# A change to a kernel

A Trainium2 kernel in raw Bass. Each change is traced through the code before it is run; then its result is given, and at the end why.

## The inputs

From the reference program:

~~~python
D_MODEL = 2048
BATCH = 1
SEQ = 256
DEPTH = 1
DEC_BATCH = 8
DEC_SEQ = 16
PAST_LEN = 256
CHUNK = 64
D_POOL = D_MODEL // 4
POOL_WINDOWS = (2, 4, 8, 16)
N_POOL_GROUPS = len(POOL_WINDOWS)
POOL_GROUP = D_POOL // N_POOL_GROUPS
POOL_HIST = max(POOL_WINDOWS) - 1
D_ATTN = D_MODEL - D_POOL
HEAD_DIM = 64
V_DIM = 2 * HEAD_DIM
N_HEADS = D_ATTN // V_DIM
ROT_DIM = HEAD_DIM // 4
ROPE_THETA = 500000.0
Q_BLOCK = 128
D_IN = D_POOL + 3 * D_ATTN
PEER_HEADS = 8
N_KEYS = 128
N_EXPERTS = N_KEYS * N_KEYS
D_KEY = 256
D_HALF = D_KEY // 2
PEER_TOPK = 16
PEER_BLOCK = 128
EPS = 1e-6
kernel_name = "hybrid_pool_diffattn_peer_stream_step"
_drawn_inputs = setup_inputs
def setup_inputs(seed: int = 0) -> dict:
    key = jax.random.key(seed)
    ks = jax.random.split(key, 24)
    f32 = jnp.float32
    nrm = lambda k, shp: jax.random.normal(k, shp, f32)
    return {
        "x_prompt": nrm(ks[0], (BATCH, SEQ, D_MODEL)),
        "x_sample": nrm(ks[1], (DEC_BATCH, DEC_SEQ, D_MODEL)),
        "cache_k": nrm(ks[2], (DEPTH, DEC_BATCH, PAST_LEN, N_HEADS, 2, HEAD_DIM)),
        "cache_v": nrm(ks[3], (DEPTH, DEC_BATCH, PAST_LEN, N_HEADS, V_DIM)),
        "state_pool": nrm(ks[4], (DEPTH, DEC_BATCH, POOL_HIST, D_POOL)),
        "norm1_g": 1.0 + 0.02 * nrm(ks[5], (DEPTH, D_MODEL)),
        "w_in": nrm(ks[6], (DEPTH, D_MODEL, D_IN)) * D_MODEL ** -0.5,
        "w_pool": nrm(ks[7], (DEPTH, N_POOL_GROUPS, POOL_GROUP, POOL_GROUP)) * POOL_GROUP ** -0.5,
        "pool_scale": 1.0 + 0.02 * nrm(ks[8], (DEPTH, D_POOL)),
        "q_norm_g": 1.0 + 0.02 * nrm(ks[9], (DEPTH, HEAD_DIM)),
        "k_norm_g": 1.0 + 0.02 * nrm(ks[10], (DEPTH, HEAD_DIM)),
        "lambda_q1": 0.1 * nrm(ks[11], (DEPTH, HEAD_DIM)),
        "lambda_k1": 0.1 * nrm(ks[12], (DEPTH, HEAD_DIM)),
        "lambda_q2": 0.1 * nrm(ks[13], (DEPTH, HEAD_DIM)),
        "lambda_k2": 0.1 * nrm(ks[14], (DEPTH, HEAD_DIM)),
        "subln_g": 1.0 + 0.02 * nrm(ks[15], (DEPTH, V_DIM)),
        "w_out": nrm(ks[16], (DEPTH, D_MODEL, D_MODEL)) * D_MODEL ** -0.5,
        "norm2_g": 1.0 + 0.02 * nrm(ks[17], (DEPTH, D_MODEL)),
        "w_pq": nrm(ks[18], (DEPTH, D_MODEL, PEER_HEADS * D_KEY)) * D_MODEL ** -0.5,
        "sub_keys": nrm(ks[19], (DEPTH, 2, N_KEYS, D_HALF)) * D_HALF ** -0.5,
        "u_tab": nrm(ks[20], (DEPTH, N_EXPERTS, D_MODEL)) * D_MODEL ** -0.5,
        "v_tab": nrm(ks[21], (DEPTH, N_EXPERTS, D_MODEL)) * PEER_HEADS ** -0.5,
    }
def setup_inputs(seed=0):
    import zlib
    import numpy as np
    out = dict(_drawn_inputs(seed))
    spreads = {}
    factors = {'pool_scale': 50.08, 'q_norm_g': 2.983, 'subln_g': 36.058, 'norm2_g': 19.117}
    for name, (base, spread) in spreads.items():
        noise = np.random.default_rng([zlib.crc32(name.encode()), seed]).standard_normal(out[name].shape)
        drawn = base * np.exp(spread * noise) if base else spread * noise
        out[name] = __import__('jax').numpy.asarray(drawn.astype(out[name].dtype))
    for name, factor in factors.items():
        out[name] = (out[name] * factor).astype(out[name].dtype)
    return out
~~~

## The kernel

This version passes the check below. Parts that the changes do not touch are left out, as marked.

~~~python
import math
from contextlib import ExitStack
import numpy as np
import concourse.bass as bass
from concourse import mybir
P = 128
D = 2048
KC = D // P
SEQ, DEC_B, DEC_S, PAST = 256, 8, 16, 256
NT = (SEQ + DEC_B * DEC_S) // P
T = NT * P
DPOOL, DATT, HEADS, HD, VD = 512, 1536, 12, 64, 128
# ... lines 13 to 19 left out
QS = HD ** -0.5
NEG = -3.0e38
W = 512
KQ = 4
# ... lines 24 to 35 left out
TU = SEQ
# ... lines 37 to 57 left out
C_ID, C_IOTA, C_ROPE, C_PM, C_SM, C_SEL, C_CV, C_INV = 0, 128, 256, 304, 368, 608, 736, 738
C_AD = C_INV + 64
C_END = C_AD + 6
# ... lines 61 to 84 left out
def hybrid_layer(nc, I, O):
# ... lines 86 to 89 left out
    with ctx:
# ... lines 91 to 94 left out
        def at(name, kb, shape, dt=F32):
            return nc.alloc_sbuf_tensor_at(name, shape, dt, offset=base + int(kb * KB))
        xTh = at("xT_hi", 0, [P, KC, T], F32R)
        xTl = at("xT_lo", 24, [P, KC, T], F32R)
# ... lines 99 to 101 left out
        cst = at("cst", 96, [P, C_END])
        m0 = 96 + (C_END * 4) / KB
        prm = at("prm", m0, [P, 512])
        MX, WK = 101.5, 149.5
# ... lines 106 to 114 left out
        ssx = prm[:, 140:143]
        rtx = prm[:, 144:147]
        rrx = prm[:, 148:151]
        ss48 = prm[:, 152:200]
        rt48 = prm[:, 200:248]
        rr48 = prm[:, 248:296]
        so16 = prm[:, 296:312]
        ro16 = prm[:, 312:328]
        rn16 = prm[:, 328:344]
        pst = prm[:, 344:364].rearrange("p (s c) -> p s c", s=2)
        sst = prm[:, 364:370]
# ... lines 126 to 136 stand in the diff
        vc = at("v_cache", WK + 26, [P, 2, 2, GW])
        oall = at("o_all", WK + 34, [P, 16, P])
        sq = at("qk_squares", WK + 42, [P, 6 * GW])
        kTc = at("kT_cache", WK + 42, [P, 2, HG, PAST])
# ... lines 141 to 154 left out
        dT = at("pool_d", 14.25, [P, 4, T])
        ptok = at("pool_tok", 0, [P, NT, W])
        hist = at("pool_hist", WK + 42, [P, W])
        wpl = at("w_pool", WK + 44, [P, 4, P])
        hh = at("h", WK, [P, NT, D])
# ... lines 160 to 166 stand in the diff
        ti = at("top_index", WK + 51, [P, NT, 16, 16], U32)
        tf = at("top_index_f", WK + 54, [P, 16, 16])
        bv = at("best", WK + 55, [P, PH, 16])
        bi = at("best_index", WK + 40, [P, PH, 16], U32)
        bhl = at("best_hl", WK + 40.5, [P, 2, PH, 16], U32)
        bhf = at("best_hl_f", WK + 55.5, [P, 2, PH, 16])
# ... lines 173 to 176 left out
        aout = at("gelu_out", MX + 40, [P, 2, TU])
# ... lines 178 to 191 left out
        psum = ctx.enter_context(nc.psum_tensor("banks", [P, 8, 512], F32))
        bank = [psum[:, i, :] for i in range(8)]
        pS = [psum[:, 1:3, 0:P], psum[:, 1:3, P:3 * P]]
        Gd = nc.dram_tensor("g_dense", (P, P, TD), F32, kind="Internal").ap()
        Ad = nc.dram_tensor("a_dense", (P, P, TU), F32, kind="Internal").ap()
        names = {}
        def sem(n):
            names[n] = ctx.enter_context(nc.semaphore(n))
            return names[n]
        S_const, small_in = sem("s_const"), sem("small_in")
        x_in = [sem(f"x_in{i}") for i in range(NT)]
# ... lines 203 to 210 stand in the diff
        kv_stored = sem("kv_stored")
        sT, sTe = sem("s_T"), sem("s_Te")
        p_tr, p_qkT, p_S, p_mx, p_exp, p_W, p_WT, p_WTe, p_o, p_oe = (sem("p_" + x) for x in "tr qkT S mx exp W WT WTe o oe".split())
        kc_in = [sem("k_cache_in0"), sem("k_cache_in1")]
        vc_in = [sem("v_cache_in0"), sem("v_cache_in1")]
        s_q, s_kt, s_kTe, s_S, s_mx, s_exp, s_M, s_w, s_we, s_o, s_oe = (sem("s_" + x) for x in "q kt kTe S mx exp M w we o oe".split())
        o_sq, o_ss, o_rt, o_n, o_t, o_hi, o_lo = (sem("o_" + x) for x in "sq ss rt n t hi lo".split())
        pl_in, pl_zero, pl_tr, pl_up, pl_d, pl_mm, pl_hi, pl_lo = (sem("pl_" + x) for x in "in zero tr up d mm hi lo".split())
        pool_out = sem("pool_out")
        h_in, h_done = sem("h_in"), sem("h_done")
        key_in, key_tr, key_ev, qT_rdy, qT_ev, sc_rdy, sc_ev = (sem(x) for x in "key_in key_tr key_ev qT_rdy qT_ev sc_rdy sc_ev".split())
        best_rdy, best_exp, rt_ready = (sem(x) for x in "best_rdy best_exp rt_ready".split())
        g_zero, g_scat = sem("g_zeroed"), sem("g_scattered")
        u_in = [sem(f"u_in{i}") for i in range(UR)]
        u_turn, u_hi_done, u_lo_done, u_used, gelu_done = (sem(x) for x in "u_turn u_hi u_lo u_used gelu_done".split())
        a_store = [sem("a_store0"), sem("a_store1")]
        ag_in = [sem("ag_in0"), sem("ag_in1")]
        v_in = [sem(f"v_in{i}") for i in range(VS)]
        row_in = [sem(f"row_in{i}") for i in range(NVB)]
        row_used = sem("row_used")
        urow_in = [sem(f"urow_in{i}") for i in range(NUB)]
        dot_done, dot_gelu = sem("dot_done"), sem("dot_gelu")
        w_mult, wh_done, wl_done, z_done, acc_done, y_done = (sem(x) for x in "w_mult wh_done wl_done z_done acc_done y_done".split())
        y_out = sem("y_out")
        pool_passed = sem("pool_passed")
        ident = cst[:, C_ID:C_ID + P]
# ... lines 237 to 247 left out
        def _(sp):
            def load(n, slot, parts, free):
                sp.wait_ge(free[0], free[1])
                for dst, src in parts:
                    sp.dma_start(dst, src).then_inc(raw_ready[slot], 16)
            def weight_step(n, slot, w, kq, cols):
                load(n, slot, [(raw[:, slot, k * W:(k + 1) * W], w[(kq * KQ + k) * P:(kq * KQ + k + 1) * P, cols])
# ... lines 255 to 260 stand in the diff
                weight_step(BASE_POOL + kq, kq % 2, I["w_in"][0], kq, ds(0, W))
            for nb in range(4):
                for i, kq in enumerate(W_OUT_ORDER):
                    weight_step(nb * 4 + (BASE_WOUT + i), i % 2, I["w_out"][0], kq, slice(nb * W, (nb + 1) * W))
            with sp.Fori(0, 4) as nb:
                for kq in range(4):
                    weight_step(nb * 4 + (BASE_WPQ + kq), kq % 2, I["w_pq"][0], kq, ds(nb * W, W))
            def u_load(m, slot):
                sp.dma_start(rawu[slot], u_v[:, ds(m, 1), :].rearrange("p o d -> p (o d)")).then_inc(u_in[slot], 16)
            def u_next(m, slot):
                sp.wait_ge(u_turn, m * 2 + (2 - 2 * UR))
                u_load(m, slot)
            def store_gelu(m, k):
                sp.wait_ge(gelu_done, m + 3)
                sp.dma_start(Ad[ds(m, 1), :, :].rearrange("o p x -> (o p) x"), aout[:, k, :]).then_inc(a_store[k], 16)
            sp.wait_ge(split_used, BASE_WPQ + 2)
            u_load(2, 2)
            u_load(3, 3)
            for m in range(2):
                sp.wait_ge(lo_done, BASE_U + m + 1)
# ... lines 281 to 299 left out
            sp.wait_ge(dot_done, DOTS)
            sp.wait_ge(g_scat, 16 * N_SCATTER)
            v_routes(0, 0)
            sp.wait_ge(u_turn, 2 * (P - 4) + 2)
            v_weights(2, 2)
            sp.wait_ge(u_turn, 2 * (P - 3) + 2)
# ... lines 306 to 309 left out
            sp.wait_ge(a_store[0], 16 * 64)
            sp.wait_ge(a_store[1], 16 * 64)
            with sp.Fori(1, P // VS) as it:
                for par in range(2):
                    sp.wait_ge(w_mult, it * 2 + (par - 1))
                    v_routes(it * 2 + par, par)
                    for q in range(2):
                        s = 2 * par + q
                        sp.wait_ge(lo_done, it * VS + (s + BASE_V - 1))
                        v_weights(it * VS + s, s)
            sp.wait_ge(row_used, SLOTS)
            sp.dma_start(y_rows[NT - 1], hh[:, NT - 1, :]).then_inc(y_out, 16)
            for t in range(NT - 1):
                for half in range(2):
                    sp.wait_ge(y_done, 4 * t + 2 * half + 2)
                    cols = slice(half * 2 * W, (half + 1) * 2 * W)
                    sp.dma_start(y_rows[t][:, cols], hh[:, t, cols]).then_inc(y_out, 16)
            sp.wait_ge(y_out, 16 * (1 + 2 * (NT - 1)))
            sp.wait_ge(kv_stored, NG * 96)
# ... lines 329 to 334 stand in the diff
            pool.dma_start(subg, I["subln_g"].rearrange("o c -> c o")).then_inc(small_in, 16)
            for m, nme in enumerate(("lambda_q1", "lambda_k1", "lambda_q2", "lambda_k2")):
                pool.dma_start(lin[:, m * HD:(m + 1) * HD], I[nme].broadcast_to([P, HD])).then_inc(small_in, 16)
# ... lines 338 to 344 stand in the diff
                    kv = I["cache_k"][0, b].rearrange("(c p) h m e -> p c (h m e)", p=P)
                    pool.dma_start(kc[:, b % 2, :, :], kv[:, :, ds(g * GW, GW)]).then_inc(kc_in[b % 2], 16)
                k_load(0)
                for b in range(DEC_B):
# ... lines 349 to 354 left out
                    if b == 1:
                        loop_wait(qk_ready, g * 2 + 2)
                        loop_wait(proj_free, g * 9 + (3 + 9))
# ... lines 358 to 366 left out
            pool.wait_ge(proj_free, 3 + 30)
            pool.dma_start(O["pool_prompt"][0, 0], ptok[P - HIST:P, 1, :]).then_inc(pool_out, 16)
            for b in range(DEC_B):
                pool.dma_start(O["pool_sample"][0, b], ptok[16 * b + 1:16 * b + 16, 2, :]).then_inc(pool_out, 16)
# ... lines 371 to 413 left out
            pool.wait_ge(u_used, P)
# ... lines 415 to 417 left out
        def _(act):
            A = nc.scalar.activation
            for one in (p_oe, s_kTe, s_exp, s_we, s_oe):
# ... lines 421 to 459 stand in the diff
            with act.Fori(0, NG) as g:
                def evac_block(blk, tiles=range(NT)):
# ... lines 462 to 468 stand in the diff
                    if s in (4, 8):
                        evac_block(m)
                        act.wait_ge(proj_free, g * 9 + (3 + 3 * m + 3))
                        A(sq[:, m * 3 * GW:(m + 1) * 3 * GW], qk[:, m, :, :].rearrange("p b c -> p (b c)"), ACT.Square).then_inc(q_sq, 1)
                    if s in (5, 9):
                        act.wait_ge(q_ss, g * 2 + (m + 1))
                        A(rt48[:, 24 * m:24 * m + 24], ss48[:, 24 * m:24 * m + 24], ACT.Sqrt, scale=1.0 / HD, bias=epsv).then_inc(q_rt, 1)
                def p_evac(h):
                    act.wait_ge(p_tr, g * 4 + (h + 1))
                    A(qkT[:, h % 2, :], bank[0][:, :], ACT.Copy).then_inc(p_qkT, 1)
                def p_exps(m):
# ... lines 480 to 482 left out
                    for c in range(2):
                        last = A(pP[:, qt, c, 0:nk], pS[qt][:, c, :], ACT.Exp,
                                 scale=QS, bias=pst[:, qt, 2 + c:3 + c], accum_out=pst[:, qt, 4 + c:5 + c])
                    last.then_inc(p_exp, 1)
                def p_wev(m):
                    nkt = m % 2 + 1
                    act.wait_ge(p_WT, g * 8 + (m + 2))
                    A(WTp[:, 0:nkt, :].rearrange("p a b -> p (a b)"), bank[3][:, 0:nkt * P], ACT.Copy).then_inc(p_WTe, 1)
                def p_oev(m):
                    act.wait_ge(p_o, g * 8 + (m + 1))
                    A(oall[:, m, :], bank[3][:, 0:P], ACT.Copy).then_inc(p_oe, 1)
# ... lines 494 to 508 left out
                for b in range(DEC_B):
                    act.wait_ge(s_mx, g * 8 + (b + 1))
                    act.wait_ge(s_w, g * 8 + (b + 1))
                    A(Ps[:, :], bank[6][:, 0:384], ACT.Exp, scale=QS, bias=sst[:, 1:2],
                      accum_out=sst[:, 2:3]).then_inc(s_exp, 1)
# ... lines 514 to 529 left out
                    A(oall[:, 8 + b, :], bank[7][:, 0:P], ACT.Copy).then_inc(s_oe, 1)
                act.wait_ge(s_oe, g * 8 + 9)
                act.wait_ge(p_oe, g * 8 + 9)
                A(sq[:, 0:D], oall[:, :, :].rearrange("p a b -> p (a b)"), ACT.Square).then_inc(o_sq, 1)
                act.wait_ge(o_ss, g + 1)
                A(ro16, so16, ACT.Sqrt, scale=1.0 / VD, bias=epsv).then_inc(o_rt, 1)
                split_hi(g * 12 + 15, 1)
                for i in range(4):
                    act.wait_ge(o_t, g * 4 + (i + 1))
                    if i < 2:
                        A(mixTh[:, ds(g * 4 + (4 + 2 * i), 2), 0:SEQ], bank[3 + i][:, :].rearrange("p (h t) -> p h t", h=2),
                          ACT.Copy, scale=subg).then_inc(o_hi, 1)
# ... lines 542 to 549 left out
            split_hi(BASE_WOUT, 0)
            act.wait_ge(o_lo, 13)
            act.wait_ge(kv_stored, NG * 96)
            act.dma_start(hist[0:DEC_B * HIST, :], I["state_pool"][0].rearrange("b j c -> (b j) c")).then_inc(pl_in, 16)
# ... lines 554 to 560 stand in the diff
            split_hi(BASE_WOUT + 1, 1)
            act.wait_ge(pl_zero, 1)
            for gg in range(4):
                act.wait_ge(pl_tr, gg + 1)
                A(ub[:, gg, 16:272], bank[3 + gg][:, 0:256], ACT.Copy)
                A(ub[:, gg, 272:528].rearrange("p (b s) -> p b s", b=8)[:, :, 16:32],
                  bank[3 + gg][:, 256:384].rearrange("p (b s) -> p b s", b=8), ACT.Copy).then_inc(pl_up, 1)
            act.wait_ge(pl_tr, 5)
            for gg in range(4):
                last = A(ub[:, gg, 272:528].rearrange("p (b s) -> p b s", b=8)[:, :, 1:16],
                         bank[7][:, gg * 120:(gg + 1) * 120].rearrange("p (b s) -> p b s", b=8), ACT.Copy)
            last.then_inc(pl_up, 1)
            split_hi(BASE_WOUT + 2, 0)
            split_hi(BASE_WOUT + 3, 1)
            for gg in range(4):
                act.wait_ge(pl_mm, gg + 1)
# ... lines 577 to 591 stand in the diff
                        act.wait_ge(qT_rdy, nb * 3 + sub + 1)
                    else:
                        act.wait_ge(split_used, BASE_WPQ + nb * 4 + 3 + 3)
# ... lines 595 to 600 stand in the diff
                    score_evac(s // 4 - 1)
            def u_hi(m, k):
                for g in range(2):
                    act.wait_ge(u_turn, 2 * m + g + 1)
                    if m >= 2:
# ... lines 606 to 615 stand in the diff
            for m in range(P):
                if m + 1 < P:
                    u_hi(m + 1, (m + 1) % 2)
                else:
                    act.wait_ge(dot_done, DOTS)
                    A(adot[:, :], adot[:, :], ACT.Gelu_apprx_tanh).then_inc(dot_gelu, 1)
                if m and tile_part(m - 1) and tile_part(m - 1)[1] == 6:
                    act.wait_ge(best_rdy, tile_part(m - 1)[0] + 1)
                    A(bv[:, :, :], bv[:, :, :], ACT.Exp).then_inc(best_exp, 1)
                gelu(m, m % 2)
            def v_hi(m, s, sets):
                act.wait_ge(v_in[s], sets * 16 + 16)
                A(vH[s], vraw[s], ACT.Copy).then_inc(hi_done, 1)
            def w_hi(j, par):
                act.wait_ge(w_mult, j + 1)
                A(wth[:, par, :, :], wt[:, par, :, :], ACT.Copy).then_inc(wh_done, 1)
# ... lines 632 to 645 left out
        def _(dve):
            V = nc.vector
            def drain():
                dve.drain()
            def refined_rsqrt(r, root, total, tmp, n):
                V.reciprocal(r, root)
                V.tensor_scalar(total, total, 1.0 / n, EPS, ALU.mult, ALU.add)
                drain()
                V.tensor_tensor(tmp, r, r, ALU.mult)
                drain()
                V.tensor_tensor(tmp, tmp, total, ALU.mult)
                drain()
                V.tensor_scalar(tmp, tmp, -0.5, 1.5, ALU.mult, ALU.add)
                drain()
                V.tensor_tensor(r, r, tmp, ALU.mult)
                drain()
            dve.sem_inc(o_lo, 1)
            dve.sem_inc(lo_done, 2)
            V.memset(epsv, EPS).then_inc(z_done, 1)
# ... lines 665 to 700 stand in the diff
            V.tensor_tensor(lin[:, 256:384].rearrange("p (m e) -> p m e", m=2), lv[:, :, 0, :], lv[:, :, 1, :], ALU.mult)
            drain()
            V.tensor_reduce(lamin[:, 0:2], lin[:, 256:384].rearrange("p (m e) -> p m e", m=2), AX.X, ALU.add).then_inc(lam_a, 1)
            dve.wait_ge(lam_b, 1)
            V.tensor_tensor(lamv, lame[:, 0:1], lame[:, 1:2], ALU.subtract)
            drain()
            V.tensor_scalar(lamv, lamv, LAM_INIT, None, ALU.add)
            drain()
            V.tensor_scalar(cvt, cst[:, C_CV + 1:C_CV + 2], lamv, None, ALU.mult)
            drain()
            V.tensor_tensor(cvec, cst[:, C_CV:C_CV + 1], cvt, ALU.subtract)
            drain()
            with dve.Fori(0, NG) as g:
                rope = cst[:, C_ROPE:C_PM].rearrange("p (t c e) -> p t c e", t=NT, c=2)
                tmp = sq[:, 0:4 * 192].rearrange("p (k t h e) -> p k t h e", k=4, t=NT, h=8)
                for s in range(SPLIT, 12):
# ... lines 717 to 723 left out
                    elif s in (6, 10):
# ... lines 725 to 728 left out
                        drain()
# ... lines 730 to 827 left out
            src, w = ub, 1
            dsts = [sA, sB, sA, sB]
            for g in range(4):
                lo_c = 2 * w - 1
                V.tensor_tensor(dsts[g][:, g:4, lo_c:UP], src[:, g:4, lo_c:UP], src[:, g:4, lo_c - w:UP - w], ALU.add)
                drain()
                src, w = dsts[g], 2 * w
# ... lines 835 to 837 left out
            for g in range(4):
# ... lines 839 to 846 left out
                drain()
                V.tensor_tensor(dT[:, g, 0:16], dT[:, g, 0:16], ub[:, g, 16:32], ALU.subtract).then_inc(pl_d, 1)
            split_lo(BASE_WOUT + 3, 1)
            for gg in range(4):
                dve.wait_ge(pl_hi, gg + 1)
                V.scalar_tensor_tensor(out=mixTl[:, gg, :], in0=bank[3 + gg][:, 0:T], scalar=pscale[:, gg:gg + 1],
                                       in1=mixTh[:, gg, :].bitcast(F32), op0=ALU.mult, op1=ALU.subtract).then_inc(pl_lo, 1)
            def add_residual(nb, tiles=range(NT)):
                for t in tiles:
                    wait_block(dve, t, 10 + nb, BASE_WOUT + 4 * nb + 3)
                    hs = hh[:, t, nb * W:(nb + 1) * W]
                    V.tensor_tensor(hs, bank[t][:, :], hs, ALU.add).then_inc(h_done, 1)
            dve.wait_ge(h_in, 48)
            for s in range(4, 16):
# ... lines 861 to 867 stand in the diff
                for t in range(NT):
                    for i in range(4 * nb, 4 * nb + 4):
                        k = slice(0, 8) if step < 3 else slice(8, 16)
                        one = scores[:, t, i * P:(i + 1) * P]
                        if step in (0, 3):
                            V.max(tv[:, t, i, k], one)
                        elif step in (1, 4):
                            V.max_index(ti[:, t, i, k], tv[:, t, i, k], one)
                        else:
                            V.match_replace(one, tv[:, t, i, 0:8], one, NEG)
# ... lines 878 to 891 stand in the diff
                                    ringH[:, k, cols].bitcast(F32), ALU.subtract).then_inc(u_lo_done, 1)
            tvh = tv[:, :, :, :].rearrange("p t (h c) k -> p t h c k", c=2)
            tfh = tf[:, :, :].rearrange("p (h c) k -> p h c k", c=2)
# ... lines 895 to 903 left out
            def routing_part(t, j):
# ... lines 905 to 928 left out
                else:
# ... lines 930 to 932 left out
                    drain()
                    V.reciprocal(bst[:, 1, :], bst[:, 0, :])
                    drain()
# ... lines 936 to 943 left out
                    drain()
                    V.tensor_scalar(routeU[:, t:t + 1, 2, :].rearrange("p o x -> p (o x)"), place, cst[:, C_AD + NT + t:C_AD + NT + t + 1],
                                    cst[:, C_AD + t:C_AD + t + 1], ALU.mult, ALU.add).then_inc(rt_ready, 1)
                drain()
            def dot(i):
                dve.wait_ge(urow_in[i % NUB], 16 * (i // NUB + 1))
                row = urow[i % NUB]
                V.tensor_tensor_reduce(row[:, :], row[:, :], xrow[:, :], 1.0, 0.0, ALU.mult, ALU.add, adot[:, i:i + 1]).then_inc(dot_done, 1)
            sweep(3 * N_SWEEPS - 1)
            dots = 0
            for m in range(P):
# ... lines 955 to 957 left out
                if tile_part(m):
                    n, j = tile_part(m)
                    routing_part(TILE_ORDER[n], j)
# ... lines 961 to 966 stand in the diff
            def w_lo(j):
                dve.wait_ge(wh_done, j + 1)
                V.tensor_tensor(wtl[:, j % 2, :, :], wt[:, j % 2, :, :], wth[:, j % 2, :, :].bitcast(F32), ALU.subtract).then_inc(wl_done, 1)
            def add_row(k):
                if k == 0:
                    dve.wait_ge(dot_gelu, 1)
                    V.tensor_tensor(wval[:, :], adot[:, :], route[:, NT - 1, 0, :], ALU.mult)
                    drain()
# ... lines 975 to 978 left out
                V.scalar_tensor_tensor(out=acc, in0=vrow[k % NVB][:, :], scalar=wval[:, k:k + 1], in1=acc,
                                       op0=ALU.mult, op1=ALU.add).then_inc(row_used, 1)
# ... lines 981 to 983 left out
            for m in range(P):
                dve.wait_ge(hi_done, BASE_V + m + 1)
                V.tensor_tensor(vL[m % VS], vraw[m % VS], vH[m % VS].bitcast(F32), ALU.subtract).then_inc(lo_done, 1)
# ... lines 987 to 1000 left out
        def _(pe):
            MM, TR = nc.tensor.matmul, nc.tensor.transpose
            for one in (p_WT, s_S, s_w):
                pe.sem_inc(one, 1)
            pe.sem_inc(split_used, 2)
# ... lines 1006 to 1028 stand in the diff
                if begin:
                    pe.wait_ge(*free(t))
# ... lines 1031 to 1036 stand in the diff
                    last.then_inc(split_used, 1)
                elif end:
                    last.then_inc(proj_ready, 1)
# ... lines 1040 to 1049 stand in the diff
                for s in range(AHEAD, 12):
                    for t in range(NT - 1 if s == 11 else NT):
                        w_in_tile(s, t)
                def p_trans(h):
# ... lines 1054 to 1155 left out
            def w_out_tile(i, t):
                nb, pos = divmod(i, 4)
# ... lines 1158 to 1175 left out
            for gg in range(4):
                pe.wait_ge(pl_d, gg + 1)
                MM(bank[3 + gg][:, 0:T], wpl[:, gg, :], dT[:, gg, :], start=True, stop=True).then_inc(pl_mm, 1)
            w_out_tile(2, 2)
            pe.wait_ge(pl_lo, 4)
# ... lines 1181 to 1194 stand in the diff
                    for sub in range(4):
# ... lines 1196 to 1217 stand in the diff
            def u_turns(n, it, slot, g):
                pe.wait_ge(u_in[slot], it * 16 + 16)
                pe.wait_ge(u_lo_done, n * 2 + (g - 1))
                for i in range(8):
                    b = 8 * g + i
                    last = TR(bank[2 + b // 4][:, b % 4 * P:(b % 4 + 1) * P], rawu[slot][:, b * P:(b + 1) * P], ident)
                last.then_inc(u_turn, 1)
            def u_step(m, it, q, turns=True):
                pe.wait_ge(gelu_done, m + 1)
                for b in range(KC):
                    if turns and b in (2, 8):
                        u_turns(m + 1, it + (q + 1) // UR, (q + 1) % UR, b // 8)
                    if b % 8 == 0:
                        pe.wait_ge(u_lo_done, m * 2 + (b // 8 + 1))
                    c = slice(b * P, (b + 1) * P)
                    k = q % 2
                    last = three(bank[k][:, 0:TU], ringH[:, k, c], ringL[:, k, c], xTh[:, b, 0:TU], xTl[:, b, 0:TU], b == 0, b == KC - 1)
                last.then_inc(u_used, 1)
            pe.wait_ge(sc_ev, 4 * NT)
# ... lines 1237 to 1294 left out
~~~

## The check

Each version is built for the chip and then run in the instruction-level simulator with its race detector on. The run must end, and the outputs must be finite and agree with the reference within bounds. A version can fail by a data race, a semaphore race, a deadlock, NaN or inf, wrong values, a read of memory that it has not written, or a refusal by the build. The simulator fills memory that was never written with NaN and refuses most reads of bytes that still belong to an earlier tile.

## Change 1, to the kernel above

~~~diff
--- before.py
+++ after.py
@@ -126,11 +126,12 @@
         lamin = prm[:, 370:374]
         epsv = prm[:, 374:375]
         nwt = prm[:, 376:424]
+        gT = prm[:, 440:472]
         lin = at("lambda_in", MX + 6, [P, 384])
         xin = at("x_tiles", WK, [P, NT, D])
         gbc = at("norm_gain", WK + 24, [P, D])
         junk = at("squares", WK + 32, [P, D])
-        xs = at("x_normed", WK + 40, [P, 2, D])
+        grow = at("gain_rows", WK + 40, [P, P])
         qk = at("qk", WK, [P, 2, NT, GW])
         vs = at("v_new", WK + 12, [P, NT, GW])
         kc = at("k_cache", WK + 18, [P, 2, 2, GW])
@@ -160,7 +161,10 @@
         scores = at("scores", MX, [P, NT, D])
         qTk = at("qT_keys", WK + 32, [P, 4, T])
         keyT = at("keysT", WK + 38, [P, 2, P])
-        keyr = at("keys_raw", WK + 39, [P, 2, P])
+        keyr = at("keys_raw", WK + 42, [P, 2, P])
+        ones = at("ones", WK + 40, [P, P])
+        diag = at("root_diag", WK + 40.5, [P, 2, P])
+        rootB = at("roots", WK + 56.5, [P, SEQ])
         cand = at("cand", WK + 32, [P, PH, 256])
         eqb = at("eq", WK + 40, [P, PH, TOPK, TOPK])
         tv = at("top_values", WK + 48, [P, NT, 16, 16])
@@ -203,8 +207,9 @@
         g_in1, g_in2 = sem("gain1_in"), sem("gain2_in")
         raw_ready = [sem("raw_ready0"), sem("raw_ready1")]
         hi_done, lo_done, split_used = sem("hi_done"), sem("lo_done"), sem("split_used")
-        n_rt, xs_ready, tr_ready, tr_hi, tr_free = (sem(x) for x in ("n_rt", "xs_ready", "tr_ready", "tr_hi", "tr_free"))
-        n_sq = sem("n_sq")
+        n_sq, n_rt, n_ready, tr_ready, tr_hi, tr_free = (sem(x) for x in "n_sq n_rt n_ready tr_ready tr_hi tr_free".split())
+        gain_turn, gain_ev = sem("gain_turned"), sem("gain_ready")
+        dg_ready, root_bc, root_ev, u_scaled = (sem(x) for x in "dg_ready root_bc root_ev u_scaled".split())
         lam_a, lam_b, lam_c = sem("lam_sums"), sem("lam_exp"), sem("lam_ready")
         proj_ready, proj_free = sem("proj_ready"), sem("proj_free")
         q_sq, q_ss, q_rt, qk_ready = sem("q_sq"), sem("q_ss"), sem("q_rt"), sem("qk_ready")
@@ -255,6 +260,8 @@
                                for k in range(KQ)], (lo_done, n + 1))
             with sp.Fori(0, NG) as g:
                 for s in range(12):
+                    if s == 1:
+                        sp.wait_ge(x_in[NT - 1], 16)
                     blk, kq = divmod(s, 4)
                     weight_step(g * 12 + s, s % 2, I["w_in"][0], kq, ds(g * GW + DPOOL + blk * DATT, W))
             for kq in range(4):
@@ -329,6 +336,9 @@
             sp.wait_ge(pool_out, 16 * 9)
         @block.gpsimd
         def _(pool):
+            xp = [I["x_prompt"][0, 0:P, :], I["x_prompt"][0, P:2 * P, :], I["x_sample"].rearrange("b s d -> (b s) d")]
+            for t in range(NT):
+                pool.dma_start(xin[:, t, :], xp[t]).then_inc(x_in[t], 16)
             for m, nme in enumerate(("q_norm_g", "k_norm_g")):
                 pool.dma_start(gqk[:, m, :], I[nme].broadcast_to([P, HD])).then_inc(small_in, 16)
             pool.dma_start(pscale, I["pool_scale"][0].rearrange("(g c) -> c g", c=P)).then_inc(small_in, 16)
@@ -338,7 +348,8 @@
             def loop_wait(sem, value, signal=pool_passed):
                 pool.wait_ge(sem, value)
                 pool.sem_inc(signal, 1)
-            pool.wait_ge(tr_free, 12)
+            pool.wait_ge(tr_free, KC)
+            pool.wait_ge(n_sq, NT)
             with pool.Fori(0, NG) as g:
                 def k_load(b):
                     loop_wait(s_kt, g * 8 + (b + 1))
@@ -421,39 +432,35 @@
                 act.sem_inc(one, 1)
             act.sem_inc(gelu_done, 2)
             xp = [I["x_prompt"][0, 0:P, :], I["x_prompt"][0, P:2 * P, :], I["x_sample"].rearrange("b s d -> (b s) d")]
-            act.dma_start(xin[:, 0, :], xp[0]).then_inc(x_in[0], 16)
             act.dma_start(cst[:, :], I["cst"]).then_inc(S_const, 16)
-            act.dma_start(gbc[:, :], I["norm1_g"].broadcast_to([P, D])).then_inc(g_in1, 16)
-            for t in range(1, NT):
-                act.dma_start(xin[:, t, :], xp[t]).then_inc(x_in[t], 16)
+            act.dma_start(grow[0:KC, :], I["norm1_g"].rearrange("o (k c) -> (o k) c", c=P)).then_inc(g_in1, 16)
+            act.dma_start(grow[KC:2 * KC, :], I["norm2_g"].rearrange("o (k c) -> (o k) c", c=P)).then_inc(g_in1, 16)
             def split_hi(n, slot, src=None):
                 if src is None:
                     act.wait_ge(raw_ready[slot], n * 32 + (64 - 32 * (slot % 2)))
                 act.wait_ge(split_used, n + 1)
                 A(ringH[:, slot, :], raw[:, slot, :], ACT.Copy).then_inc(hi_done, 1)
-            def norm_part(p, src, ready):
-                def root(t):
-                    act.wait_ge(*ready(t))
-                    A(junk[:, :], src[:, t, :], ACT.Square, accum_out=ssx[:, t:t + 1]).then_inc(n_sq, 1)
-                    act.wait_ge(n_sq, p * 3 + t + 1)
-                    A(rtx[:, t:t + 1], ssx[:, t:t + 1], ACT.Sqrt, scale=1.0 / D, bias=epsv).then_inc(n_rt, 1)
-                def hi(t):
-                    for q in range(4):
-                        n = p * 12 + t * 4 + q
-                        act.wait_ge(tr_ready, n + 1)
-                        A(xTh[:, 4 * q:4 * q + 4, t * P:(t + 1) * P],
-                          bank[3 + q][:, :].rearrange("p (k t) -> p k t", k=4), ACT.Copy).then_inc(tr_hi, 1)
-                root(0)
-                root(1)
-                root(2)
-                hi(0)
-                hi(1)
-                hi(2)
-            act.wait_ge(S_const, 16)
+            def x_hi(p, k):
+                act.wait_ge(tr_ready, p * KC + k + 1)
+                A(xTh[:, k, :], bank[4 + k % 4][:, 0:T], ACT.Copy, scale=gT[:, p * KC + k:p * KC + k + 1]).then_inc(tr_hi, 1)
+            def square(p, t, src):
+                A(junk[:, :], src[:, t, :], ACT.Square, accum_out=ssx[:, t:t + 1]).then_inc(n_sq, 1)
+                act.wait_ge(n_sq, p * NT + t + 1)
+            def roots():
+                A(rtx, ssx, ACT.Sqrt, scale=1.0 / D, bias=epsv).then_inc(n_rt, 1)
             act.wait_ge(z_done, 1)
-            norm_part(0, xin, lambda t: (x_in[t], 16))
+            split_hi(0, 0)
+            act.wait_ge(gain_turn, 1)
+            A(gT, bank[3][:, 0:2 * KC], ACT.Copy).then_inc(gain_ev, 1)
+            act.wait_ge(gain_ev, 1)
             for s in range(SPLIT):
-                split_hi(s, s % 2)
+                if s:
+                    split_hi(s, s % 2)
+                for k in range(4 * s, 4 * s + 4):
+                    x_hi(0, k)
+                if s < NT:
+                    square(0, s, xin)
+            roots()
             act.wait_ge(small_in, 16 * 8)
             act.wait_ge(lam_a, 1)
             A(lame, lamin[:, 0:2], ACT.Exp).then_inc(lam_b, 1)
@@ -462,7 +469,8 @@
                     dst = qk[:, blk, :, :] if blk < 2 else vs[:, :, :]
                     for t in tiles:
                         wait_block(act, t, g * 3 + blk, g * 12 + (4 * blk + 3))
-                        A(dst[:, t, :], bank[t][:, :], ACT.Copy).then_inc(proj_free, 1)
+                        act.wait_ge(n_ready, 1)
+                        A(dst[:, t, :], bank[t][:, :], ACT.Copy, scale=rrx[:, t:t + 1]).then_inc(proj_free, 1)
                 for s in range(SPLIT, 12):
                     split_hi(g * 12 + s, s % 2)
                     m = s // 4 - 1
@@ -554,7 +562,7 @@
             act.dma_start(wpl[:, :, :], I["w_pool"][0].rearrange("g c d -> c g d")).then_inc(pl_in, 16)
             for t in range(NT):
                 wait_block(act, t, 9, BASE_POOL + 3)
-                A(ptok[:, t, :], bank[t][:, :], ACT.Copy).then_inc(proj_free, 1)
+                A(ptok[:, t, :], bank[t][:, :], ACT.Copy, scale=rrx[:, t:t + 1]).then_inc(proj_free, 1)
             for t in range(NT):
                 act.dma_start(hh[:, t, :], xp[t]).then_inc(h_in, 16)
             act.dma_start(gbc[:, :], I["norm2_g"].broadcast_to([P, D])).then_inc(g_in2, 16)
@@ -577,15 +585,15 @@
                 A(mixTh[:, gg, :], bank[3 + gg][:, 0:T], ACT.Copy, scale=pscale[:, gg:gg + 1]).then_inc(pl_hi, 1)
             for s in range(4, 16):
                 split_hi(BASE_WOUT + s, s % 2)
-            act.wait_ge(pool_out, 16 * 9)
-            norm_part(1, hh, lambda t: (h_done, 10 + t))
-            act.dma_start(keyr[:, :, :], I["sub_keys"][0].rearrange("c k d -> k c d")).then_inc(key_in, 16)
-            act.wait_ge(key_tr, 1)
-            A(keyT[:, :, :].rearrange("p c k -> p (c k)"), bank[7][:, 0:256], ACT.Copy).then_inc(key_ev, 1)
+                if s in (6, 10, 14):
+                    act.wait_ge(pool_out, 16 * 9)
+                    for k in range(s - 6, s - 2):
+                        x_hi(1, k)
             def score_evac(nb):
                 for t in range(NT):
                     act.wait_ge(sc_rdy, nb * 3 + t + 1)
-                    A(scores[:, t, nb * W:(nb + 1) * W], bank[4 + t][:, :], ACT.Copy).then_inc(sc_ev, 1)
+                    act.wait_ge(n_ready, 2)
+                    A(scores[:, t, nb * W:(nb + 1) * W], bank[4 + t][:, :], ACT.Copy, scale=rrx[:, t:t + 1]).then_inc(sc_ev, 1)
             def q_evac(nb):
                 for sub in range(4):
                     if sub < 3:
@@ -595,6 +603,22 @@
                     A(qTk[:, sub, :], bank[sub][:, 0:T], ACT.Copy).then_inc(qT_ev, 1)
             for s in range(16):
                 split_hi(BASE_WPQ + s, s % 2)
+                if s == 0:
+                    act.dma_start(keyr[:, :, :], I["sub_keys"][0].rearrange("c k d -> k c d")).then_inc(key_in, 16)
+                    for t in range(NT):
+                        act.wait_ge(h_done, 10 + t)
+                        square(1, t, hh)
+                    roots()
+                if s == 1:
+                    for k in range(12, KC):
+                        x_hi(1, k)
+                if s == 3:
+                    act.wait_ge(key_tr, 1)
+                    A(keyT[:, :, :].rearrange("p c k -> p (c k)"), bank[7][:, 0:256], ACT.Copy).then_inc(key_ev, 1)
+                if s == 4:
+                    act.wait_ge(root_bc, 1)
+                    act.wait_ge(g_zero, 16 * (P // 8))
+                    A(rootB[:, :], bank[7][:, 256:512], ACT.Copy).then_inc(root_ev, 1)
                 if s % 4 == 0 and s:
                     q_evac(s // 4 - 1)
                 if s % 4 == 1 and s > 1:
@@ -606,10 +630,8 @@
                         act.wait_ge(u_used, m - 1)
                     A(ringH[:, k, g * 2 * W:(g + 1) * 2 * W], psum[:, 2 + 2 * g:4 + 2 * g, :], ACT.Copy).then_inc(u_hi_done, 1)
             def gelu(m, k):
-                act.wait_ge(u_used, m + 1)
-                if m >= 2:
-                    act.wait_ge(a_store[k], 16 * (m // 2))
-                A(aout[:, k, :], bank[k][:, 0:TU], ACT.Gelu_apprx_tanh).then_inc(gelu_done, 1)
+                act.wait_ge(u_scaled, m + 1)
+                A(aout[:, k, :], aout[:, k, :], ACT.Gelu_apprx_tanh).then_inc(gelu_done, 1)
             q_evac(3)
             score_evac(3)
             u_hi(0, 0)
@@ -665,36 +687,22 @@
             def split_lo(n, slot):
                 dve.wait_ge(hi_done, n + 1)
                 V.tensor_tensor(ringL[:, slot, :], raw[:, slot, :], ringH[:, slot, :].bitcast(F32), ALU.subtract).then_inc(lo_done, 1)
-            def norm_part(p, src, gain, before=lambda t: None):
-                def scaled(t):
-                    dve.wait_ge(n_rt, p * 3 + t + 1)
-                    refined_rsqrt(rrx[:, t:t + 1], rtx[:, t:t + 1], ssx[:, t:t + 1], nwt[:, 0:1], D)
-                    if t == 0:
-                        dve.wait_ge(*gain)
-                    if t == 2:
-                        dve.wait_ge(tr_ready, p * 12 + 4)
-                    V.scalar_tensor_tensor(out=xs[:, t % 2, :], in0=src[:, t, :], scalar=rrx[:, t:t + 1], in1=gbc[:, :],
-                                           op0=ALU.mult, op1=ALU.mult).then_inc(xs_ready, 1)
-                def lo(t):
-                    for q in range(4):
-                        n = p * 12 + t * 4 + q
-                        dve.wait_ge(tr_hi, n + 1)
-                        V.tensor_tensor(xTl[:, 4 * q:4 * q + 4, t * P:(t + 1) * P],
-                                        bank[3 + q][:, :].rearrange("p (k t) -> p k t", k=4),
-                                        xTh[:, 4 * q:4 * q + 4, t * P:(t + 1) * P].bitcast(F32), ALU.subtract).then_inc(tr_free, 1)
-                before(0)
-                scaled(0)
-                before(1)
-                before(2)
-                scaled(1)
-                lo(0)
-                scaled(2)
-                lo(1)
-                lo(2)
-            norm_part(0, xin, (g_in1, 16))
-            dve.wait_ge(tr_free, 12)
+            def x_lo(p, k):
+                dve.wait_ge(tr_hi, p * KC + k + 1)
+                V.scalar_tensor_tensor(out=xTl[:, k, :], in0=bank[4 + k % 4][:, 0:T], scalar=gT[:, p * KC + k:p * KC + k + 1],
+                                       in1=xTh[:, k, :].bitcast(F32), op0=ALU.mult, op1=ALU.subtract).then_inc(tr_free, 1)
+            def row_roots(p):
+                dve.wait_ge(n_rt, p + 1)
+                refined_rsqrt(rrx, rtx, ssx, nwt[:, 0:NT], D)
+                dve.drain().then_inc(n_ready, 1)
+            split_lo(0, 0)
+            dve.wait_ge(gain_ev, 1)
             for s in range(SPLIT):
-                split_lo(s, s % 2)
+                if s:
+                    split_lo(s, s % 2)
+                for k in range(4 * s, 4 * s + 4):
+                    x_lo(0, k)
+            row_roots(0)
             dve.wait_ge(S_const, 16)
             dve.wait_ge(small_in, 16 * 8)
             lv = lin[:, 0:4 * HD].rearrange("p (m c e) -> p m c e", m=2, c=2)
@@ -861,7 +869,9 @@
                 split_lo(BASE_WOUT + s, s % 2)
                 if s % 4 == 0:
                     add_residual(s // 4 - 1)
-            norm_part(1, hh, (g_in2, 16), lambda t: add_residual(3, (t,)))
+                if s in (6, 10, 14):
+                    for k in range(s - 6, s - 2):
+                        x_lo(1, k)
             def sweep(n):
                 nb, step = divmod(n, N_SWEEPS)
                 dve.wait_ge(sc_ev, 3 * nb + 3)
@@ -878,14 +888,34 @@
                 drain()
             for s in range(16):
                 split_lo(BASE_WPQ + s, s % 2)
+                if s == 0:
+                    add_residual(3)
+                    V.memset(ones[:, :], 1.0)
+                if s == 1:
+                    for k in range(12, KC):
+                        x_lo(1, k)
+                    row_roots(1)
+                    for t in range(2):
+                        last = V.tensor_scalar(diag[:, t, :], ident, rrx[:, t:t + 1], None, ALU.mult)
+                    last.then_inc(dg_ready, 1)
                 if s == 2:
+                    dve.wait_ge(g_in2, 16)
                     V.scalar_tensor_tensor(out=xrow[:, :], in0=hh[:, NT - 1, :], scalar=rrx[:, NT - 1:NT], in1=gbc[:, :],
                                            op0=ALU.mult, op1=ALU.mult)
                     drain()
                 for n in SWEEPS_AT.get(s, ()):
                     sweep(n)
+            def scaled(m, k):
+                dve.wait_ge(u_used, m + 1)
+                if m >= 2:
+                    dve.wait_ge(a_store[k], 16 * (m // 2))
+                if m == 0:
+                    dve.wait_ge(root_ev, 1)
+                V.tensor_tensor(aout[:, k, :], bank[k][:, 0:TU], rootB[:, :], ALU.mult).then_inc(u_scaled, 1)
             def u_lo(m, k):
                 for g in range(2):
+                    if g == 1 and m >= 2:
+                        scaled(m - 2, k)
                     cols = slice(g * 2 * W, (g + 1) * 2 * W)
                     dve.wait_ge(u_hi_done, 2 * m + g + 1)
                     V.tensor_tensor(ringL[:, k, cols], psum[:, 2 + 2 * g:4 + 2 * g, :].rearrange("p b x -> p (b x)"),
@@ -961,6 +991,8 @@
                 while dots < dots_after(m):
                     dot(dots)
                     dots += 1
+            scaled(P - 2, 0)
+            scaled(P - 1, 1)
             def w_product(j):
                 dve.wait_ge(ag_in[j % 2], 32 * (j // 2 + 1))
                 V.tensor_tensor(wt[:, j % 2, :, :], at_[:, j % 2, :, :], gt[:, j % 2, :, :], ALU.mult).then_inc(w_mult, 1)
@@ -1006,23 +1038,19 @@
             pe.sem_inc(s_o, 2)
             pe.sem_inc(s_kt, 2)
             pe.wait_ge(S_const, 16)
-            def norm_part(p):
+            def x_turn(p, k, t):
+                src = xin if p == 0 else hh
+                return TR(bank[4 + k % 4][:, t * P:(t + 1) * P], src[:, t, k * P:(k + 1) * P], ident)
+            def next_turn(p, k):
+                pe.wait_ge(tr_free, p * KC + k - 3)
                 for t in range(NT):
-                    pe.wait_ge(xs_ready, p * 3 + t + 1)
-                    for q in range(4):
-                        n = p * 12 + t * 4 + q
-                        if n >= 4:
-                            pe.wait_ge(tr_free, n - 3)
-                        for i in range(4):
-                            k = 4 * q + i
-                            last = TR(bank[3 + q][:, i * P:(i + 1) * P], xs[:, t % 2, k * P:(k + 1) * P], ident)
-                        last.then_inc(tr_ready, 1)
-                pe.wait_ge(tr_free, p * 12 + 12)
+                    last = x_turn(p, k, t)
+                last.then_inc(tr_ready, 1)
             def three(out, h1, l1, h2, l2, first, last):
                 MM(out, h1, h2, start=first, stop=False)
                 MM(out, h1, l2, start=False, stop=False)
                 return MM(out, l1, h2, start=False, stop=last)
-            def weight_tile(n, slot, kq, t, xh, xl, free, order=(0, 1, 2, 3)):
+            def weight_tile(n, slot, kq, t, xh, xl, free, order=(0, 1, 2, 3), turned=None):
                 if t == 0:
                     pe.wait_ge(lo_done, n + 3)
                 begin, end = kq == order[0], kq == order[3]
@@ -1031,6 +1059,8 @@
                 for k in range(KQ):
                     c = slice(k * W, (k + 1) * W)
                     ts = slice(t * P, (t + 1) * P)
+                    if turned is not None and t == 0:
+                        pe.wait_ge(tr_free, turned + k + 1)
                     last = three(bank[t][:, :], xh[:, kq * KQ + k, ts], xl[:, kq * KQ + k, ts],
                                  ringH[:, slot, c], ringL[:, slot, c], begin and k == 0, end and k == KQ - 1)
                 if t == NT - 1:
@@ -1040,10 +1070,21 @@
             def weight_step(n, slot, kq, xh, xl, free):
                 for t in range(NT):
                     weight_tile(n, slot, kq, t, xh, xl, free)
-            norm_part(0)
+            pe.wait_ge(g_in1, 32)
+            TR(bank[3][:, 0:2 * KC], grow[0:2 * KC, :], cst[0:2 * KC, C_ID:C_ID + 2 * KC]).then_inc(gain_turn, 1)
+            for t in range(NT):
+                pe.wait_ge(x_in[t], 16)
+                for k in range(4):
+                    last = x_turn(0, k, t)
+                    if t == NT - 1:
+                        last.then_inc(tr_ready, 1)
             pe.sem_inc(proj_free, 3)
             for s in range(AHEAD):
-                weight_step(s, s % 2, s, xTh, xTl, lambda t: (proj_free, t + 1))
+                for t in range(NT):
+                    weight_tile(s, s % 2, s, t, xTh, xTl, lambda t: (proj_free, t + 1), turned=4 * s)
+                    for k in range(4 * s + 4 + 2 * t, 4 * s + 6 + 2 * t) if t < 2 else ():
+                        next_turn(0, k)
+            pe.wait_ge(tr_free, KC)
             with pe.Fori(0, NG) as g:
                 def w_in_tile(s, t):
                     weight_tile(g * 12 + s, s % 2, s % 4, t, xTh, xTl, lambda t: (proj_free, g * 9 + (s // 4 * 3 + t + 1)))
@@ -1181,14 +1222,13 @@
             for i in range(3, 16):
                 for t in range(NT):
                     w_out_tile(i, t)
-            norm_part(1)
-            pe.wait_ge(key_in, 16)
-            for c in range(2):
-                last = TR(bank[7][:, c * P:(c + 1) * P], keyr[:, c, :], ident)
-            last.then_inc(key_tr, 1)
-            pe.wait_ge(key_ev, 1)
+                if i in (5, 9, 13):
+                    pe.wait_ge(h_done, (i - 5) // 4 * NT + NT)
+                    for k in range(i - 5, i - 1):
+                        next_turn(1, k)
             def key_scores(nb):
                 pe.wait_ge(qT_ev, nb * 4 + 4)
+                pe.wait_ge(key_ev, 1)
                 if nb:
                     pe.wait_ge(sc_ev, nb * 3)
                 for t in range(NT):
@@ -1196,22 +1236,40 @@
                         last = MM(bank[4 + t][:, sub * P:(sub + 1) * P], qTk[:, sub, t * P:(t + 1) * P], keyT[:, sub % 2, :],
                                   start=True, stop=True)
                     last.then_inc(sc_rdy, 1)
-            pe.wait_ge(h_done, 12)
             for nb in range(4):
                 for kq in range(4):
                     n = BASE_WPQ + nb * 4 + kq
                     pe.wait_ge(lo_done, n + 3)
-                    for sub in range(4):
+                    if nb == 0:
+                        pe.wait_ge(tr_free, KC + KQ * kq + KQ)
+                    subs = (3, 0, 1, 2) if nb == 0 and kq == 0 else (0, 1, 2, 3)
+                    for sub in subs:
                         if kq == 0 and nb:
                             pe.wait_ge(qT_ev, (nb - 1) * 4 + sub + 1)
+                        elif kq == 0 and sub < NT:
+                            pe.wait_ge(h_done, 10 + sub)
                         for k in range(KQ):
                             c = slice(k * W + sub * P, k * W + (sub + 1) * P)
                             last = three(bank[sub][:, 0:T], ringH[:, kq % 2, c], ringL[:, kq % 2, c],
                                          xTh[:, kq * KQ + k, :], xTl[:, kq * KQ + k, :], kq == 0 and k == 0, kq == 3 and k == KQ - 1)
-                        if sub == 3:
+                        if sub == subs[3]:
                             last.then_inc(split_used, 1)
                         elif kq == 3:
                             last.then_inc(qT_rdy, 1)
+                    if nb == 0 and kq == 0:
+                        for k in range(12, KC):
+                            next_turn(1, k)
+                    if nb == 0 and kq == 1:
+                        pe.wait_ge(key_in, 16)
+                        pe.wait_ge(tr_free, 2 * KC)
+                        for c in range(2):
+                            last = TR(bank[7][:, c * P:(c + 1) * P], keyr[:, c, :], ident)
+                        last.then_inc(key_tr, 1)
+                    if nb == 0 and kq == 2:
+                        pe.wait_ge(dg_ready, 1)
+                        for t in range(2):
+                            last = MM(bank[7][:, 256 + t * P:256 + (t + 1) * P], ones[:, :], diag[:, t, :], start=True, stop=True)
+                        last.then_inc(root_bc, 1)
                     if kq == 0 and nb:
                         key_scores(nb - 1)
             key_scores(3)
~~~

### Trace

1. The hunks in order.
- Buffers: `gT` takes prm columns 440:472. `grow` (WK+40) replaces `xs`. `keyr` moves to WK+42. `ones`, `diag` and `rootB` are new, at WK+40, WK+40.5 and WK+56.5.
- Semaphores: `xs_ready` goes. `n_ready`, `gain_turn`, `gain_ev`, `dg_ready`, `root_bc`, `root_ev` and `u_scaled` come.
- SP: a wait on x_in[2] at s == 1.
- Pool: it loads x, and waits `tr_free` KC and `n_sq` NT.
- ACT: gain rows, `x_hi`, `square`, `roots`; scaled evacuations by `rrx`; second-norm pieces inside the w_out and w_pq loops; `gelu` now works in place on `aout` after `u_scaled`.
- DVE: `x_lo`, `row_roots`, `diag`, and `scaled`, called from `u_lo` and twice after the loop.
- PE: raw x transposes into banks 4..7, a gain transpose into bank 3, keys and root broadcast in bank 7.

2. Gain path. PE waits `g_in1` 32, two DMAs of 16, and reads `grow[0:2 * KC, :]`, 32 rows, all written. The identity slice is 32x32 and the output is bank 3, columns 0:32. ACT copies it to `gT` and waits `gain_ev`; DVE waits `gain_ev` too. Every byte read has been written.

3. First norm on PE. x_turn for k = 0..3 over t = 0..2 gives four `tr_ready` at t == 2. Trip s = 0 does next_turn 4..7 (`tr_free` 1..4), s = 1 does 8..11, s = 2 does 12..15. AHEAD is left out; 3 fits the ranges exactly, and 4 would index k = 16. ACT at s = 0: `split_hi(0, 0)`, x_hi 0..3; DVE does x_lo 0..3, so `tr_free` is 4 and PE step 0 runs. Then `split_hi(2, 0)` needs `split_used` 3, given by PE step 0, which needs nothing later. No cycle appears here.

4. Does `square` read xin before it is loaded? It has no x_in wait, but x_hi(0, 3) precedes it and waits `tr_ready` 4, which PE raises after waiting all three x_in. That wait orders it.

5. `rrx`: `row_roots(0)` waits `n_rt` 1 and increments `n_ready` on a drain; evacuations wait `n_ready` 1. The rewrite in `row_roots(1)` waits `n_rt` 2, which ACT raises after `act.wait_ge(pool_out, 16 * 9)`. Pool sends that output after `proj_free` 33, so the ptok copies that read the old `rrx` are done.

6. Second norm. PE at i = 5 waits `h_done` 3 and turns k = 0..3, the columns of nb 0; i = 9 waits 6; i = 13 waits 9. DVE adds residuals at s = 4, 8 and 12, before its x_lo at 6, 10 and 14. ptok lies at 0, over xTh; x_hi(1, 0) comes after the `pool_out` wait. In w_pq, sub 3 goes first on bank 3, whose `pl_lo` readers PE awaited; subs 0..2 wait `h_done` 10..12. k = 12..15 turn after kq 0, and kq 3 needs `tr_free` 32. The order is met.

7. Bank 7. Keys go to columns 0:256 after kq 1, and PE waits `tr_free` 2 * KC first, so k = 15's readers are finished. After kq 2, PE writes columns 256:512 with only `dg_ready` awaited. ACT copies columns 0:256 at s == 3 after `key_tr`, and PE waits `key_ev` only in `key_scores`. Nothing printed orders that ACT read with the PE write in the same bank. The Trainium skill's PSUM page says two engines on one bank and quadrant collide even at disjoint columns. In time, a whole kq 2 step of 48 matmuls sits between, against one split and a short copy on ACT, so an overlap is unlikely. This is a possible fault, not a certain one.

8. The u loop. ACT prints `u_hi(0, 0)`, then for m = 0: `u_hi(1, 1)`, then `gelu(0, 0)`; for m = 1: `u_hi(2, 0)`, then `gelu(1, 1)`. `gelu` now begins `act.wait_ge(u_scaled, m + 1)`. So gelu(0) needs `u_scaled` 1, which only `scaled` increments. Where is scaled(0) called? In `u_lo`: `if g == 1 and m >= 2: scaled(m - 2, k)`, so in u_lo(2), second half. The calls after the loop are scaled(126) and scaled(127).

9. What does u_lo(2) need before that line? Its g = 0 trip runs `dve.wait_ge(u_hi_done, 2 * m + g + 1)`, that is 5. `u_hi` increments twice per m: u_hi(0) gives 2, u_hi(1) gives 4, and the fifth comes from u_hi(2), g = 0. ACT issues u_hi(2) only in trip m = 1, after gelu(0).

10. Can something else break the ring? A pre-increment of `u_scaled` would have to be an added line, and the diff adds none; `act.sem_inc(gelu_done, 2)` serves PE's banks. The start of `u_hi_done` fits none either: u_lo(0) waits 1 and 2, exactly the increments of u_hi(0). The DVE call lines of u_lo are left out, but wherever they stand scaled(0) sits behind the g = 0 wait of u_lo(2). ACT is in order: a wait at gelu(0) holds u_hi(2). So ACT waits for DVE's scaled(0), and DVE waits for ACT's u_hi(2). The old `gelu` waited on `u_used`, which PE gives, and had no such ring. PE stops too: u_step(1) wants `u_lo_done` 4, which u_lo(1) gives, but u_step(2) wants `gelu_done` 3.

11. The rest. `rootB` at WK+56.5 is written after `g_zero` and read by scaled(0) after `root_ev`; its neighbour `bhf` ends at 56.5. The space limit cannot be formed, since the base is left out. `diag` and `ones` are written before `dg_ready`. `scaled` has one PSUM input and one SBUF input, which is legal on DVE.

12. Weighing. The ring of steps 8 to 10 holds on every schedule: gelu(0) behind `u_scaled`, u_lo(2) behind `u_hi_done` 5. The bank 7 pair of step 7 comes earlier in the run, but only matters if unordered accesses to disjoint columns are reported. The forecast is that the run stops in the u loop with ACT, DVE and PE all waiting.

Verdict before the run: it deadlocks (chance of passing: 4 in 100).

### Result

The version failed with a data race.

~~~text
PsumBankConflict: PSUM bank conflict (core 0): PE WRITE(banks) and the earlier Activation READ(banks) both use PSUM bank 7, partitions 0-31, and nothing orders them: the earlier instruction is Activation instruction #441 and engine PE is only synchronized with Activation instructions through #439.
Prior Instruction I-3494 : ACT Activation wait:S[key_tr]>=1 out=[dt.float32@keysT_90_set:[[256, 128], [1, 256]]] in=[dt.float32@banks_set+3584:[[4096, 128], [1, 256]], 0, 1, 0] func=ActivationFunctionType.Copy  update:S[key_ev]++1
Current Instruction I-10086 :  PE Matmult wait:S[dg_ready]>=1 out=[dt.float32@banks_set+3840:[[4096, 128], [1, 128]]] in=[dt.float32@root_diag_93_set:[[256, 128], [1, 128]], dt.float32@ones_92_set:[[128, 128], [1, 128]]] start_tensor_calc=True stop_tensor_calc=True tile_size=(128, 128) tile_position=(0, 0) 
~~~

## Trying a fix

Step 7 found it: PE's matmul into bank 7 (I-10086), waiting only `dg_ready`, meets ACT's `keyT` copy (#441); PE knows ACT through #439. PE must await `key_ev` there. The ring of steps 8 to 10 remains behind it, so `scaled` must precede `u_lo`'s first wait.

~~~diff
--- before.py
+++ after.py
@@ -915,5 +915,5 @@
             def u_lo(m, k):
                 for g in range(2):
-                    if g == 1 and m >= 2:
+                    if g == 0 and m >= 2:
                         scaled(m - 2, k)
                     cols = slice(g * 2 * W, (g + 1) * 2 * W)
@@ -1268,4 +1268,5 @@
                     if nb == 0 and kq == 2:
                         pe.wait_ge(dg_ready, 1)
+                        pe.wait_ge(key_ev, 1)
                         for t in range(2):
                             last = MM(bank[7][:, 256 + t * P:256 + (t + 1) * P], ones[:, :], diag[:, t, :], start=True, stop=True)
~~~

`key_ev` orders the key copy before the root matmuls; that copy needs only `key_tr` and PE's step kq 1, so the wait closes no ring. `scaled(0)` now needs `u_used` 1, which PE gives after `u_lo(0)`, so `gelu(0)` can run and release `u_hi(2)`. The `a_store` counts stay the same. The risk is in the buffers and waits left out, such as the neighbours of `rootB` and `gT`, and in further faults behind the first. Chance of passing: 82 in 100.

The patched version passed the check.

The run confirms that the race is gone and the u loop ends; the patched version was not run on a chip. Both edits cure by real order, but neither was tested alone. "needs only `key_tr` and PE's step kq 1" is false: ACT's copy also follows `split_hi(BASE_WPQ + s, s % 2)` at s == 3, which waits for `raw_ready` as well as for that PE step. No printed line makes this load wait for the root broadcast, so the wait still closes no ring. The root broadcast now waits for that copy, and each `u_lo` from m = 2 starts after `scaled(m - 2, k)`. `key_ev` could also be awaited after the key transposes.

## Why change 1 failed

Two engines in one bank and partitions need an order, whatever the columns. The earlier kernel had `pe.wait_ge(key_ev, 1)` straight after the key transposes, and no root broadcast. In the u loop the signal `u_scaled` 1 must not stand behind the wait for `u_hi_done` 5, which ACT raises only after it has passed its wait for that signal; the old `gelu` waited for PE's `u_used`. On a chip the Trainium skill's PSUM page measures such bank pairs as `PSUM_COLLISION` with wrong read data, at disjoint columns too. A run is harmed if the two overlap in time; how often they would was not run.

The trace in hindsight. Step 7 found the exact pair: "PE writes columns 256:512 with only `dg_ready` awaited". It then weighed how likely an overlap in time was ("an overlap is unlikely") and called the fault possible. Step 12 left in doubt whether disjoint columns are reported. The race detector asks for an order, not for timing, and step 7 had itself cited bank and quadrant as the unit. The w_pq loop runs before the u loop, so the unordered pair is met first and the run fails with a data race, not with the deadlock that the verdict named.

The ring of steps 8 to 10 recounts correctly from the code, but the failing run stopped before that point, so the deadlock itself was never seen. The patched version has no such ring, because `scaled(0)` now stands before the wait for `u_hi_done` 5, and its run ended. It shows that this order works, not what the old one would have done.

To carry over. When a change moves a wait on a PSUM reader later and adds a write to the same bank, check that the write is still ordered after that reader, directly or through other waits, whatever the columns. An unordered pair of two engines in one bank and quadrant counts as certain under a race detector, however far apart the two seem in time.
